# A change to a kernel

A Trainium2 kernel in raw Bass. Each change is traced through the code before it is run; then its result is given, and at the end why.

## The inputs

From the reference program:

~~~python
D_MODEL = 1024
BATCH = 1
SEQ = 256
DEPTH = 2
DEC_BATCH = 8
DEC_SEQ = 8
PAST_LEN = 1024
PAGE_SIZE = 128
D_MIX = D_MODEL
D_A = D_MIX // 2
H_A = 4
DV_A = D_A // H_A
DQK_A = DV_A // 2
D_B = D_MIX - D_A
H_B = 4
DK_B = D_B // H_B
DV_B = D_B // H_B
CONV_W = 4
CHUNK = 64
Q_BLOCK = 128
D_FF = 2816
N_EXPERTS = 8
TOP_K = 2
D_FF_E = 2816
ALPHA = (2 * DEPTH) ** 0.25
BETA_INIT = (8 * DEPTH) ** -0.25
LN_EPS = 1e-5
N_DENSE = (DEPTH + 1) // 2
N_MOE = DEPTH // 2
A_Q = 2 * H_A * DQK_A
A_K = 2 * H_A * DQK_A
A_V = H_A * DV_A
B_QKV = 3 * D_B
B_BETA = H_B
B_DECAY = H_B
B_GATE = D_B
D_IN = A_Q + A_K + A_V + B_QKV + B_BETA + B_DECAY + B_GATE
SPLIT_IDX = (A_Q, A_Q + A_K, A_Q + A_K + A_V, A_Q + A_K + A_V + B_QKV,
             A_Q + A_K + A_V + B_QKV + B_BETA, A_Q + A_K + A_V + B_QKV + B_BETA + B_DECAY)
kernel_name = 'hymba_diffattn_gdn_deepnorm_adaln_step'
~~~

The reference program's inputs, by name, type and shape:

~~~text
x_prompt: float32 [1, 256, 1024]
x_sample: float32 [8, 8, 1024]
cache_k: float32 [2, 80, 128, 4, 128]
cache_v: float32 [2, 80, 128, 4, 128]
state_conv: float32 [2, 8, 3, 1536]
state_delta: float32 [2, 8, 4, 128, 128]
page_table: int32 [8, 8]
c_prompt: float32 [1, 1024]
c_sample: float32 [8, 1024]
w_in: float32 [2, 1024, 3592]
w_out: float32 [2, 1024, 1024]
lam_params: float32 [2, 4, 64]
subln_a: float32 [2, 128]
conv_w: float32 [2, 4, 1536]
a_log: float32 [2, 4]
dt_bias: float32 [2, 4]
norm_b: float32 [2, 128]
ada_w: float32 [2, 1024, 6144]
ada_b: float32 [2, 6144]
ln1_g: float32 [2, 1024]
ln1_b: float32 [2, 1024]
ln2_g: float32 [2, 1024]
ln2_b: float32 [2, 1024]
dense_w_up: float32 [1, 1024, 5632]
dense_w_down: float32 [1, 2816, 1024]
moe_router: float32 [1, 1024, 8]
moe_router_b: float32 [1, 8]
moe_w_up: float32 [1, 8, 1024, 5632]
moe_w_down: float32 [1, 8, 2816, 1024]
~~~

## The kernel

This version passes the check below. Parts that the changes do not touch are left out, as marked.

~~~python
from contextlib import ExitStack
import math
import numpy as np
import concourse.bass as bass
from concourse import mybir
ALU = mybir.AluOpType
ACT = mybir.ActivationFunctionType
AX = mybir.AxisListType
F32 = mybir.dt.float32
I32 = mybir.dt.int32
P = 128
D = 1024
KT = D // P
# ... lines 14 to 17 left out
NTOK = SEQ + NS
DEPTH = 2
H = 4
DQK = 64
PAST = 1024
# ... lines 23 to 31 left out
ALPHA = (2 * DEPTH) ** 0.25
LN_EPS = 1e-5
NEG = -1e30
LAM_INIT = [0.8 - 0.6 * math.exp(-0.3 * l) for l in range(DEPTH)]
SLOPE = [2.0 ** (-8.0 * (h + 1) / H) for h in range(H)]
LEVELS = [1, 2, 4, 8, 16, 32, 64]
# ... lines 38 to 54 stand in the diff
C_ROW = C_LOW + 64
C_IOTA = C_ROW + 3
C_GRP = C_IOTA + NTOK
C_PAIR = C_GRP + 9
C_KQ = C_PAIR + 64
C_QV = C_KQ + 64
NC = C_QV + 8
# ... lines 62 to 79 left out
def constant_tables():
# ... lines 81 to 92 left out
    row = np.arange(P)
# ... lines 94 to 104 left out
    for qt in range(2):
        q, k = qt * P + np.arange(P)[:, None], np.arange(SEQ)[None, :]
        dp[:, qt] = np.where(q >= k, k - q, NEG)
    ds = (np.arange(PAST)[None, :] - (PAST + rt[:, None])).astype(np.float32)
# ... lines 109 to 118 left out
        self.eng, self.sem, self.n, self.extra, self.start = eng, sem, 0, 0, 0
# ... lines 120 to 128 left out
def trunk_kernel(nc, x_p, x_s, cache_k, cache_v, st_conv, st_delta, ptab, c_p, c_s, w_in, w_out, lam_p,
# ... lines 130 to 132 left out
    with ExitStack() as ctx:
        def sb(name, shape, dt=F32):
            return ctx.enter_context(nc.sbuf_tensor(name, shape, dt))
        def sem(name):
            return ctx.enter_context(nc.semaphore(name))
        ps = ctx.enter_context(nc.psum_tensor("ps", [P, 8, 512], F32))
# ... lines 139 to 142 left out
        pA = big[:, 0:12 * NTOK].rearrange("p (f t) -> p f t", t=NTOK)
# ... lines 144 to 151 left out
        mod = sb("mod", [P, DEPTH, 48, 9])
        arena = sb("arena", [P, ARENA])
        at = [0]
# ... lines 155 to 158 left out
        va = piece(3 * 512).rearrange("p (a n) -> p a n", a=3)
        vrow = piece(4 * P).rearrange("p (a n) -> p a n", a=4)
# ... lines 161 to 165 left out
        kst = piece(3 * 512).rearrange("p (a n) -> p a n", a=3)
        vecT = sb("vecT", [P, 3, P])
        siluC = sb("siluC", [P, KT, 32])
        C = sb("C", [P, NC])
# ... lines 170 to 201 left out
        oA = cut(H * NTOK).rearrange("p (h t) -> p h t", h=H)
        ptr = ptb[:, 0:4, :].rearrange("p a n -> p (a n)").rearrange("p (a n) -> p a n", a=2)
# ... lines 204 to 217 left out
        hrow = cut(3 * D).rearrange("p (a n) -> p a n", a=3)
        frow = cut(3 * D).rearrange("p (a n) -> p a n", a=3)
        XE = cut(KT * XN).rearrange("p (k t) -> p k t", k=KT)
        Sel, SelG = [cut(3 * XN).rearrange("p (a t) -> p a t", a=3) for _ in range(2)]
        GT = cut(3 * NTOK).rearrange("p (a t) -> p a t", a=3)
        silB = hT
        at[0] = 0
# ... lines 225 to 230 stand in the diff
            return t.rearrange("p (h t) -> p h t", h=H)[:, :, 0:a]
        s_tab = sem("tables_loaded")
        s_pt = sem("page_table_loaded")
        s_ones = sem("ones_written")
        s_full = [sem(f"chunk_loaded_{i}") for i in range(RING)]
        s_chunk = sem("chunk_done")
        s_vecT = sem("vectors_transposed")
        s_vec = sem("vectors_copied")
        s_xt = sem("x_transposed")
        s_silc = sem("silu_c")
# ... lines 241 to 247 stand in the diff
        s_sq = sem("ln_squared")
        s_var = sem("ln_var")
# ... lines 250 to 271 left out
        s_l2r = sem("l2_rinv")
        s_l2d = sem("l2_done")
        s_lam = sem("lambda_ready")
        s_pS = sem("p_scores")
# ... lines 276 to 281 left out
        s_pO = sem("p_out")
# ... lines 283 to 372 left out
        block = ctx.enter_context(nc.Block())
        def full(pos, e=0):
# ... lines 375 to 380 stand in the diff
        def moe_slot(p, nk, W):
            return ring[:, (POS_MLP[1] + p) % RING, 0:nk * W].rearrange("p (k n) -> p k n", n=W)
        def moe_done(p, i):
            return s_chunk, POS_MLP[1] + p + 1 + i * PAIR_POS
# ... lines 385 to 396 left out
        def wsrc(w, col):
            return w[:, bass.ds(col, CH)].rearrange("(k p) n -> p k n", p=P)
        N_TAB = [0]
        def tables(sp):
            def ld(dst, src):
                N_TAB[0] += 16
                sp.dma_start(dst, src).then_inc(s_tab, 16)
# ... lines 404 to 417 left out
            for l in range(DEPTH):
                ld(wba[:, l * KT:(l + 1) * KT, :], w_in[l][:, 3072:3080].rearrange("(k p) n -> p k n", p=P))
                ld(lamb[:, l, :], lam_p[l:l + 1].rearrange("o a b -> o (a b)").to_broadcast([P, 256]))
                ld(adt[:, 0, l, :], a_log[l:l + 1, :].to_broadcast([P, H]))
                ld(adt[:, 1, l, :], dt_bias[l:l + 1, :].to_broadcast([P, H]))
            ld(wr[:, 0:KT, :], m_r[0].rearrange("(k p) n -> p k n", p=P))
            ld(brb[:], m_rb[0:1, :].to_broadcast([P, NE]))
        N_TABLES = 16 * 26
        @block.sync
        def _(sp):
            tables(sp)
            assert N_TAB[0] == N_TABLES, N_TAB[0]
            sp.dma_start(pt_sb[:], ptab.rearrange("(o a) b -> o (a b)", o=1)).then_inc(s_pt, 16)
            def load(dst, src, pos, e=0, first=False):
# ... lines 432 to 444 stand in the diff
                        p = pos + 2 * j + part
                        load(chunk(p), wsrc(w_up, part * FF + CH * j), p, e)
                for d in range(4):
                    for n, (f0, nf) in enumerate(DN_ROWS):
                        p = pos + 2 * UP + 3 * d + n
                        load(chunk(p)[:, 0:nf, :],
                             w_dn[f0 * P:(f0 + nf) * P, CH * d:CH * (d + 1)].rearrange("(k p) n -> p k n", p=P), p, e)
                for p in range(pos + MLP_CH, pos + MLP_POS):
                    sp.wait_ge(s_chunk, p - RING + 1 + e * MLP_POS)
                    sp.sem_inc(full(p)[0], 16)
            for l in range(DEPTH):
                if l > 0:
                    sp.wait_ge(s_chunk, POS_VO[l - 1] + N_VO)
                sp.dma_start(rowb[0:24, :], st_conv[l].rearrange("s r n -> (s r) n")).then_inc(s_hist, 16)
                for c in range(N_WIN):
# ... lines 460 to 467 stand in the diff
                    sp.wait_ge(s_mB, 3 * l)
                    sp.wait_ge(s_out, 16 * 8 * l)
                def v_pages(s):
                    for p in range(NPG):
                        pg = sp.value_load(pt_sb[0:1, bass.ds(s * NPG + p, 1)], min_val=0, max_val=NPOOL - 1)
                        if l or not isinstance(s, int):
                            sp.wait_ge(s_vd, 64 * l + s * NPG + p - 7)
                        sp.dma_start(vring[:, p, :], cache_v[l, bass.ds(pg, 1)].rearrange("o k h d -> (o k) (h d)")
                                     ).then_inc(s_vf[p], 16)
                v_pages(0)
                with sp.Fori(1, NSEQ) as s:
# ... lines 479 to 481 left out
                else:
                    sp.wait_ge(s_route, 1)
                    with sp.Fori(0, PAIRS) as i:
# ... lines 485 to 487 left out
                        def slot(p, dst, src):
                            sp.wait_ge(s_chunk, POS_MLP[1] + p - RING + 1 + i * PAIR_POS)
                            sp.dma_start(dst, src.rearrange("(k p) n -> p k n", p=P)).then_inc(moe_full(p, i)[0], 16)
# ... lines 491 to 503 left out
        def _(pool):
            link = Chain(pool, s_cp)
            nc.gpsimd.memset(onesm[:], 1.0).then_inc(s_ones, 1)
            nc.gpsimd.memset(mean1[:], 1.0 / D).then_inc(s_ones, 1)
# ... lines 508 to 512 left out
            nc.gpsimd.memset(siluC[:], 0.0).then_inc(s_ones, 1)
            nc.gpsimd.memset(wba[:, DEPTH * KT:, :], 0.0).then_inc(s_ones, 1)
# ... lines 515 to 554 left out
        def _(pe):
            mm, tr = nc.tensor.matmul, nc.tensor.transpose
            def ln(n):
                for k in range(KT):
                    pe.wait_ge(s_lnin, KT * n + k + 1)
                    m = mm(ps[:, 0, 0:NTOK], mean1[:], xT[:, k, :], start=(k == 0), stop=(k == KT - 1))
                m.then_inc(s_mean, 1)
                for k in range(KT):
                    if k % 2 == 0:
                        pe.wait_ge(s_sq, 4 * n + k // 2 + 1)
                    m = mm(ps[:, 1, 0:NTOK], mean1[:], sq[:, k, :], start=(k == 0), stop=(k == KT - 1))
                m.then_inc(s_var, 1)
            def take(pos, e=0):
                pe.wait_ge(*full(pos, e))
                return chunk(pos)
# ... lines 570 to 589 left out
            def up(pos, e, nff, rhs, n):
                for j in range(UP):
# ... lines 592 to 595 left out
                    two_tiles(w, b, rhs, n).then_inc(s_chunk, 1)
                    w = take(pos + 2 * j + 1, e)
                    two_tiles(w, b + 2, rhs, n).then_inc(s_chunk, 1)
                pe.wait_ge(s_ff, nff + UP)
            def dense():
                up(POS_MLP[0], 0, 0, hT, NTOK)
                for d in range(4):
                    for i, (f0, nf) in enumerate(DN_ROWS):
# ... lines 604 to 608 left out
                        m.then_inc(s_chunk, 1 + (MLP_POS - MLP_CH if d == 3 and i == 2 else 0))
# ... lines 610 to 620 left out
            def big_slot(ci, j, i, h):
# ... lines 622 to 640 left out
                if len(halves) == 1:
                    m.then_inc(s_chunk, 1)
                elif h == 1:
                    m.then_inc(s_chunk, 2)
                elif q == 1:
                    m.then_inc(s_bh, 1)
            def small_slot(ci, cj, j, i):
# ... lines 648 to 672 left out
                if len(BIG[ci][0]) == 1:
                    m.then_inc(s_chunk, 1)
            def turn_small(cj, c, i):
                M, G = SMALL[cj]
                bank = 6 + c % 2
# ... lines 678 to 690 left out
            def down_big(ci, d, i):
# ... lines 692 to 699 left out
                m.then_inc(s_chunk, 1)
            def down_small(cj, d, i):
# ... lines 702 to 718 left out
                m.then_inc(s_chunk, 1)
# ... lines 720 to 769 left out
            for b, n in enumerate((100, 96, 64, 72)):
                m = tr(ps[:, 0, b * P:b * P + n], vrow[0:n, b, :], ident[0:n, 0:n])
            m.then_inc(s_vecT, 1)
            for k in range(KT):
                if k >= 4:
                    pe.wait_ge(s_lnin, k - 3)
                for t, (c0, nt) in enumerate(TILES):
# ... lines 777 to 809 stand in the diff
                    m = tr(ps[:, 7, 24 * f:24 * f + 24], rowb[0:24, f * P:(f + 1) * P], ident[0:24, 0:24])
                m.then_inc(s_histT, 1)
                for c in range(N_WIN):
                    w = take(POS_WIN[l] + c)
                    if c == 3:
                        pe.wait_ge(s_histc, l + 1)
                    if c >= 4:
                        pe.wait_ge(s_pev, N_WIN * l + c - 3)
                    two_tiles(w, 2 * (c % 4), hT).then_inc(s_chunk, 1)
                pe.wait_ge(s_pev, N_WIN * (l + 1))
                narrow(wba[:, l * KT:, :], 6)
                for c in range(2):
                    w = take(POS_VO[l] + c)
# ... lines 823 to 826 left out
                    m.then_inc(s_chunk, 1)
# ... lines 828 to 834 left out
                pe.wait_ge(s_pev, N_WIN * (l + 1))
# ... lines 836 to 849 left out
                units = [(h, qt) for h in range(H) for qt in range(2)]
                def scores(u):
                    h, qt = units[u]
                    nk = P * (qt + 1)
# ... lines 854 to 856 left out
                        pe.wait_ge(s_l2r, 4 * (l + 1))
                    if u >= 2:
# ... lines 859 to 871 stand in the diff
                    for kb in range(qt + 1):
                        m = tr(ps[:, 4, kb * P:(kb + 1) * P], scb[:, u % 2, kb * P:(kb + 1) * P], ident)
                    m.then_inc(s_pT, 1)
                    pe.wait_ge(s_pTc, 8 * l + u + 1)
                    if u >= 2:
                        pe.wait_ge(s_pO, 8 * l + u - 1)
                    for kb in range(qt + 1):
# ... lines 879 to 885 stand in the diff
                    def turn(n):
                        pe.wait_ge(s_kf[n % 4], 16 * (4 * g + n // 4 + 1))
# ... lines 888 to 953 left out
                def prepare(T):
                    c0, nt = TILES[T]
# ... lines 956 to 1006 left out
                def outputs(T):
                    c0, nt = TILES[T]
# ... lines 1009 to 1073 left out
                levels((2,))
                pe.wait_ge(s_g2c, 17 * l + 17)
                outputs(2)
# ... lines 1077 to 1083 stand in the diff
                h_ready(2 * l + 1)
                if l == 0:
                    dense()
                else:
                    narrow(wr, 7)
                    narrow_rows(DEPTH, 6).then_inc(s_rt, 1)
                    for t, (c0, nt) in enumerate(TILES):
                        for k in range(KT):
                            m = tr(ps[0:nt, 2 * t + k // 4, (k % 4) * P:(k % 4 + 1) * P], hT[:, k, c0:c0 + nt], ident)
                    m.then_inc(s_hrT, 1)
                    pe.wait_ge(s_sel, 1)
                    for t, (c0, nt) in enumerate(TILES):
# ... lines 1096 to 1108 left out
            for t, (c0, nt) in enumerate(TILES):
                for k in range(KT):
                    m = tr(ps[0:nt, 2 * t + k // 4, (k % 4) * P:(k % 4 + 1) * P], xT[:, k, c0:c0 + nt], ident)
                m.then_inc(s_yT, 1)
        @block.scalar
        def _(act):
            A = nc.scalar.activation
            link = Chain(act, s_ca)
            def ln_stats(n):
                for p in range(4):
                    act.wait_ge(s_xc, 4 * n + p + 1)
                    A(sq[:, 2 * p:2 * p + 2, :], xc[:, 2 * p:2 * p + 2, :], ACT.Square).then_inc(s_sq, 1)
                act.wait_ge(s_var, n + 1)
# ... lines 1122 to 1128 stand in the diff
                      bias=mod[:, l, 24 * half + k, 0:1]).then_inc(s_h, 1)
            def ln_post(n, l, half):
                ln_stats(n)
                for k in range(KT):
                    act.wait_ge(s_xn, 4 * n + k // 2 + 1)
                    c = 32 * half + 8 * l + k
                    A(xT[:, k, :], xc[:, k, :], ACT.Identity, scale=vecT[:, 2, c:c + 1],
                      bias=vecT[:, 2, c + 16:c + 17]).then_inc(s_lnin, 1)
# ... lines 1137 to 1142 left out
            cps = ps[:, 0, 3 * P:3 * P + 72]
            A(vecT[:, 0, 0:100], ps[:, 0, 0:100], ACT.Copy).then_inc(s_vec, 1)
            A(vecT[:, 1, 0:96], ps[:, 0, P:P + 96], ACT.Copy).then_inc(s_vec, 1)
# ... lines 1146 to 1163 stand in the diff
                ln_mod(4 * l, l, 0)
                act.wait_ge(s_histT, l + 1)
                A(pBs[:, :, :, 0:3], ps[:, 7, 0:288].rearrange("p (f s r) -> p f s r", f=12, r=3), ACT.Copy).then_inc(s_histc, 1)
# ... lines 1167 to 1169 left out
                for c in range(N_WIN):
                    act.wait_ge(s_chunk, POS_WIN[l] + c + 1)
                    b = 2 * (c % 4)
                    if c < 4:
                        A(pA[:, 2 * c:2 * c + 2, :], ps[:, b:b + 2, 0:NTOK], ACT.Copy,
# ... lines 1175 to 1182 left out
                    else:
                        f = 8 + 2 * (c - 10)
                        A(pA[:, f:f + 2, :], ps[:, b:b + 2, 0:NTOK], ACT.Silu).then_inc(s_pev, 1)
# ... lines 1186 to 1206 left out
                for u in range(8):
                    h, qt = u // 2, u % 2
                    nk = P * (qt + 1)
                    act.wait_ge(s_pM, 8 * l + u + 1)
                    for m_ in range(2):
                        m = A(scb[:, u % 2, 512 * m_:512 * m_ + nk], scb[:, u % 2, 512 * m_:512 * m_ + nk], ACT.Exp,
                              bias=small[:, 100 + 4 * (u % 2) + m_:101 + 4 * (u % 2) + m_],
                              accum_out=small[:, 102 + 4 * (u % 2) + m_:103 + 4 * (u % 2) + m_])
# ... lines 1215 to 1220 stand in the diff
                    A(ptr[:, u % 2, 0:nk], ps[:, 4, 0:nk], ACT.Copy).then_inc(s_pTc, 1)
                    act.wait_ge(s_pV, 8 * l + u + 1)
                    A(oA[:, h, qt * P:(qt + 1) * P], ps[:, 5 + u % 2, 0:P], ACT.Copy).then_inc(s_pO, 1)
                act.wait_ge(s_qbz, l + 1)
                def pair_q(i):
                    if l or not (isinstance(i, int) and i == 0):
                        act.wait_ge(s_sS, NPAIR * l + i)
                    for a in range(2):
                        for m_ in range(2):
                            r = slice(64 * m_, 64 * m_ + 64)
                            m = A(qbd[r, a, :, 16 * a + 8 * m_:16 * a + 8 * m_ + 8],
                                  pA[r, 0:H, bass.ds(SEQ + a * DSEQ + i * (2 * DSEQ), DSEQ)], ACT.Copy)
                    m.then_inc(s_qb, 1)
                def pair_k(i, ns):
                    g = NPAIR * l + i
                    for n in ns:
                        act.wait_ge(s_kt, 16 * g + n + 1)
                        if not (l == 0 and isinstance(i, int) and i == 0 and n < 2):
                            act.wait_ge(s_kmm, 16 * g + n - 1)
                        A(ktb[:, n % 2, :], ps[:, n % 2, :], ACT.Copy).then_inc(s_ktA, 1)
# ... lines 1241 to 1243 left out
                def pair_out(i):
# ... lines 1245 to 1248 left out
                    A(ptb[:, 0:4, :], ps[:, 5, :].rearrange("p (a n) -> p a n", a=4), ACT.Copy).then_inc(s_sTc, 1)
                    for a in range(2):
                        act.wait_ge(s_sV, 2 * g + a + 1)
                        A(ob[:, a, :], ps[:, 7 - 2 * a, 0:P], ACT.Copy).then_inc(s_ob, 1)
                    act.wait_ge(s_oT, g + 1)
                    A(oA[:, :, bass.ds(SEQ + i * (2 * DSEQ), 2 * DSEQ)].rearrange("p h (a t) -> p h a t", a=2),
                      ps[:, 6, 0:64].rearrange("p (a h t) -> p h a t", a=2, h=H), ACT.Copy).then_inc(s_sO, 1)
# ... lines 1256 to 1270 left out
                for h in range(H + 1):
                    if h < H:
                        if h >= 2:
                            act.wait_ge(s_os, H * l + h - 1)
                        A(ctmp[:, h % 2, :], oA[:, h, :], ACT.Square).then_inc(s_oq, 1)
# ... lines 1276 to 1281 left out
                def prepare(T):
                    c0, nt = TILES[T]
# ... lines 1284 to 1296 left out
                def levels(tiles):
                    nt = TILES[tiles[0]][1]
                    for v in range(3 if tiles[0] == 2 else 7):
                        for x, T in enumerate(tiles):
                            i0 = 17 * l + (14 if T == 2 else 0) + len(tiles) * v + x
                            act.wait_ge(s_g1, i0 + 1)
                            A(c3(PREP[T][10], nt)[0:nt], c3(ps[0:nt, LEVEL_BANKS[T][0], :], nt), ACT.Copy).then_inc(s_g1c, 1)
                def outputs(T):
                    c0, nt = TILES[T]
                    n = 3 * l + T
                    smp = T == 2
                    if smp:
                        act.wait_ge(s_kqS, l + 1)
                        act.wait_ge(s_g2c, 17 * l + 17)
                        A(Rsb, ps[:, 1:3, :].rearrange("p b n -> p (b n)"), ACT.Copy).then_inc(s_kqc, 1)
# ... lines 1312 to 1316 left out
                    A(rr[0:nt, :], ps[0:nt, 2, :], ACT.Copy).then_inc(s_gr, 1)
                    act.wait_ge(s_gV, n + 1)
                    A(vn[0:nt, :], ps[0:nt, 3, :], ACT.Copy).then_inc(s_gv, 1)
# ... lines 1320 to 1340 left out
                def silu(pos, e, n0, n, first):
                    for j in range(UP):
                        act.wait_ge(s_chunk, pos + 2 * j + 1 + e * MLP_POS)
# ... lines 1344 to 1346 left out
                def pack(ci, cj, i):
                    N = places(ci, cj)[3]
                    for k in range(KT):
                        act.wait_ge(s_xeT, KT * i + k + 1)
                        A(XE[:, k, 0:N], ps[:, k, 0:N], ACT.Copy).then_inc(s_xe, 1)
# ... lines 1352 to 1375 left out
                def turn_small(cj, c, i):
                    M, G = SMALL[cj]
                    bank = 6 + c % 2
# ... lines 1379 to 1390 left out
                def gate_rows(ci, cj, i):
                    act.wait_ge(*moe_done(DN_POS + 22, i))
                    A(frow[:, 0, :].rearrange("p (b n) -> p b n", b=2), ps[:, 0:2, :], ACT.Copy).then_inc(s_fr, 1)
# ... lines 1394 to 1396 left out
                    for r, nr in enumerate(blocks):
                        act.wait_ge(s_gtT, 6 * i + per * (r + 1))
                        A(GT[0:nr, r, :], ps[0:nr, banks[r], 0:NTOK], ACT.Copy).then_inc(s_gt, per)
# ... lines 1400 to 1412 left out
                else:
                    act.wait_ge(s_out, 16 * 8 * DEPTH)
                    act.wait_ge(s_hrT, 1)
                    for t, (c0, nt) in enumerate(TILES):
                        A(hrow[0:nt, t, :].rearrange("p (a n) -> p a n", a=2), ps[0:nt, 2 * t:2 * t + 2, :], ACT.Copy).then_inc(s_hr, 1)
# ... lines 1418 to 1423 left out
            for t, (c0, nt) in enumerate(TILES):
                act.wait_ge(s_yT, t + 1)
                A(yrow[0:nt, t, :].rearrange("p (a n) -> p a n", a=2), ps[0:nt, 2 * t:2 * t + 2, :], ACT.Copy).then_inc(s_y, 1)
        @block.vector
        def _(dve):
            V = nc.vector
            link = Chain(dve, s_cd)
            def ln(n):
                dve.wait_ge(s_mean, n + 1)
                for p in range(4):
                    V.tensor_tensor(xc[:, 2 * p:2 * p + 2, :], xT[:, 2 * p:2 * p + 2, :],
                                    ps[:, 0:1, 0:NTOK].to_broadcast([P, 2, NTOK]), ALU.subtract).then_inc(s_xc, 1)
                dve.wait_ge(s_rstd, n + 1)
                for p in range(4):
                    V.tensor_tensor(xc[:, 2 * p:2 * p + 2, :], xc[:, 2 * p:2 * p + 2, :],
                                    rstd[:, 0:1, :].to_broadcast([P, 2, NTOK]), ALU.mult).then_inc(s_xn, 1)
            def seqs(t):
                return t.rearrange("p k (s r) -> p k s r", r=DSEQ)
            def per_seq(l, f0, nf):
# ... lines 1443 to 1455 stand in the diff
                t = seqs(ctmp[:, :, 0:NS])
                dve.wait_ge(s_lnin, KT * (4 * l + 2 * half + 1) + k0)
                link(V.tensor_tensor(t, seqs(src[:, :, SEQ:NTOK]), per_seq(l, g0, 2), ALU.mult))
                V.tensor_tensor(xT[:, k0:k0 + 2, SEQ:], xT[:, k0:k0 + 2, SEQ:], ctmp[:, :, 0:NS], ALU.add).then_inc(s_lnin, 2)
            for k in range(KT):
# ... lines 1461 to 1478 stand in the diff
                    m = V.tensor_reduce(lamw[:, a:a + 1], ctmp[:, 0, 0:64], AX.X, ALU.add)
                    if a == 0:
# ... lines 1481 to 1484 left out
                link(V.tensor_scalar(lamc[:, l, 0:1], lamw[:, 4:5], -LAM_INIT[l], None, ALU.add))
                link(V.scalar_tensor_tensor(out=lamc[:, l, 1:2], in0=C[:, C_ROW + 2:C_ROW + 3], scalar=lamc[:, l, 0:1],
# ... lines 1487 to 1493 stand in the diff
                for f in range(12):
                    dve.wait_ge(s_pev, N_WIN * l + 5 + f // 2)
# ... lines 1496 to 1500 left out
                    wc = lambda i: vecT[:, 1, 48 * l + 12 * i + f:48 * l + 12 * i + f + 1]
                    V.tensor_scalar(out_p, pB[:, f, 0:SEQ], wc(0), None, ALU.mult)
                    link(V.tensor_scalar(out_s, smp[:, :, 0:DSEQ], wc(0), None, ALU.mult))
                    for i in range(1, CW):
                        m = V.scalar_tensor_tensor(out=out_p, in0=pB[:, f, i:i + SEQ], scalar=wc(i), in1=out_p, op0=ALU.mult, op1=ALU.add)
                        m = V.scalar_tensor_tensor(out=out_s, in0=smp[:, :, i:i + DSEQ], scalar=wc(i), in1=out_s, op0=ALU.mult, op1=ALU.add)
# ... lines 1507 to 1522 left out
                for c in range(2):
                    dve.wait_ge(s_chunk, POS_VO[l] + c + 1)
# ... lines 1525 to 1533 left out
                V.tensor_copy(kst[0:NS, 2, :], ps[0:NS, 2, :]).then_inc(s_kst, 1)
# ... lines 1535 to 1541 left out
                link(V.tensor_scalar(small[:, 36:48], small[:, 36:48], 1.0, None, ALU.add))
                link(V.reciprocal(small[:, 36:48], small[:, 36:48]))
                link(V.scalar_tensor_tensor(out=small[:, 24:36], in0=small[:, 24:36], scalar=0.0, in1=small[:, 48:60],
                                            op0=ALU.max, op1=ALU.add))
                link(V.tensor_tensor(u, u, bc3(small[:, 60:64]), ALU.mult))
                V.tensor_scalar(small[:, 24:36], small[:, 24:36], -1.0, None, ALU.mult).then_inc(s_bt, 1)
                def p_max(uu):
                    h, qt = uu // 2, uu % 2
                    nk = P * (qt + 1)
                    dve.wait_ge(s_pS, 8 * l + uu + 1)
                    if uu >= 2:
# ... lines 1553 to 1559 stand in the diff
                                    AX.X, ALU.max, negate=True).then_inc(s_pM, 1)
                def p_probs(uu):
                    nk = P * (uu % 2 + 1)
                    b = 102 + 4 * (uu % 2)
                    dve.wait_ge(s_pE, 8 * l + uu + 1)
                    link(V.reciprocal(small[:, b:b + 2], small[:, b:b + 2]))
                    link(V.tensor_scalar(small[:, b + 1:b + 2], small[:, b + 1:b + 2], lamc[:, l, 0:1], None, ALU.mult))
                    p1, p2 = scb[:, uu % 2, 0:nk], scb[:, uu % 2, 512:512 + nk]
                    link(V.tensor_scalar(p1, p1, small[:, b:b + 1], None, ALU.mult))
                    V.scalar_tensor_tensor(out=p1, in0=p2, scalar=small[:, b + 1:b + 2], in1=p1, op0=ALU.mult, op1=ALU.add).then_inc(s_pA, 1)
                p_max(0)
# ... lines 1571 to 1577 stand in the diff
                    if l or not (isinstance(i, int) and i == 0):
                        dve.wait_ge(s_sT, g)
                    V.scalar_tensor_tensor(out=scb[:, 0, 0:PAST], in0=dS[:], scalar=C[:, C_ROW:C_ROW + 1],
                                           in1=ps[:, 2:4, :].rearrange("p a n -> p (a n)"), op0=ALU.mult, op1=ALU.add)
                    link(V.scalar_tensor_tensor(out=scb[:, 0, PAST:PAST + NS], in0=dN[:, bass.ds(i, 1), :].rearrange("p o n -> p (o n)"),
                                                scalar=C[:, C_ROW:C_ROW + 1], in1=ps[:, 4, 0:NS], op0=ALU.mult, op1=ALU.add))
# ... lines 1584 to 1588 left out
                    if l or not (isinstance(i, int) and i == 0):
# ... lines 1590 to 1611 left out
                def prepare(T):
                    c0, nt = TILES[T]
# ... lines 1614 to 1650 left out
                def right_side(T):
                    c0, nt = TILES[T]
# ... lines 1653 to 1670 left out
                def sample_states():
# ... lines 1672 to 1684 left out
                    V.tensor_tensor(c3(oG, nt), c3(ps[:, 4, :], nt), c3(qd, nt), ALU.add).then_inc(s_goa, 1)
# ... lines 1686 to 1693 left out
                def mix(T):
                    c0, nt = TILES[T]
# ... lines 1696 to 1698 left out
                    V.scalar_tensor_tensor(out=mixT[:, 4:8, c0:c0 + nt], in0=c3(oG, nt), scalar=vecT[:, 0, 98 + l:99 + l],
                                           in1=pA[:, 8:12, c0:c0 + nt], op0=ALU.mult, op1=ALU.mult).then_inc(s_mB, 1)
# ... lines 1701 to 1716 left out
                    m = V.tensor_copy(kqp[:, h, 0:NSEQ, 8:16], c3(qd, NS)[:, h, :].rearrange("p (s t) -> p s t", t=DSEQ))
                m.then_inc(s_kq, 1)
                right_side(2)
# ... lines 1720 to 1726 stand in the diff
                ln(4 * l + 1)
                ln_mod(4 * l + 2, l, 1)
                dve.wait_ge(s_xa, 2 * l + 2)
                def swiglu(pos, e, n0, n, js):
                    for j in js:
                        dve.wait_ge(s_sil, n0 + j + 1)
                        dve.wait_ge(s_chunk, pos + 2 * j + 2 + e * MLP_POS)
# ... lines 1734 to 1795 left out
                def pair(i, final=False):
# ... lines 1797 to 1801 left out
                    for k in range(KT):
                        dve.wait_ge(s_cb, KT * i + k + 1)
                        dve.wait_ge(s_fa, KT * (i + 1))
                        V.tensor_tensor(mixT[:, k, :], mixT[:, k, :], ps[:, k, 0:NTOK], ALU.add).then_inc(s_fa, 1)
                if l == 0:
                    swiglu(POS_MLP[0], 0, 0, NTOK, range(UP))
                    for d in range(4):
                        dve.wait_ge(s_chunk, POS_MLP[0] + 2 * UP + 3 * d + 3)
                        residual(ps[:, 2 * d:2 * d + 2, :], 2 * d, l, 1)
                else:
                    dve.wait_ge(s_nar, DEPTH + 1)
# ... lines 1813 to 1859 left out
                    V.tensor_scalar(order[:], small[:, 16:24], -1.0, None, ALU.add).then_inc(s_route, 1)
# ... lines 1861 to 1866 left out
                    V.tensor_tensor(cls[:], small[:, 32:40], small[:, 40:48], ALU.add).then_inc(s_route, 1)
                    dve.wait_ge(s_out, 16 * 8 * DEPTH)
# ... lines 1869 to 1903 left out
~~~

## The check

Each version is built for the chip and then run in the instruction-level simulator with its race detector on. The run must end, and the outputs must be finite and agree with the reference within bounds. A version can fail by a data race, a semaphore race, a deadlock, NaN or inf, wrong values, a read of memory that it has not written, or a refusal by the build. The simulator fills memory that was never written with NaN and refuses most reads of bytes that still belong to an earlier tile.

## Change 1, to the kernel above

~~~diff
--- before.py
+++ after.py
@@ -38,17 +38,20 @@
 TILES = [(0, 128), (128, 128), (256, 64)]
 RING = 6
 CH = 256
-ADA_CH = 6 * D // CH
+ADA_EARLY = 2 * D // CH
+ADA_LATE = 4 * D // CH
 WIN_COLS = [0, 256, 512, 768] + [1536 + 256 * j for j in range(6)] + [3080, 3336]
 N_WIN = len(WIN_COLS)
-N_VO = 6
+N_VO = 6 + ADA_LATE
 UP = FF // CH
 DN_ROWS = [(0, 8), (8, 8), (16, 6)]
 MLP_CH = 2 * UP + 4 * len(DN_ROWS)
 MLP_POS = 36
-POS_WIN = [2 * ADA_CH, 2 * ADA_CH + N_WIN + N_VO + MLP_POS]
+POS_WIN = [2 * ADA_EARLY, 2 * ADA_EARLY + N_WIN + N_VO + MLP_POS]
 POS_VO = [p + N_WIN for p in POS_WIN]
 POS_MLP = [p + N_VO for p in POS_VO]
+POS_ADA = [p + 2 for p in POS_VO]
+POS_WO = [p + 2 + ADA_LATE for p in POS_VO]
 C_ID, C_TRI, C_TRIS, C_SAME, C_LEV = 0, 128, 256, 320, 384
 C_SEQM = C_LEV + 7 * 128
 C_LOW = C_SEQM + 8
@@ -225,6 +228,7 @@
         ffS = piece(FT * P).rearrange("p (f t) -> p f t", f=FT)
         silS, ffr = [piece(512) for _ in range(2)]
         sil = kst[:, :, :].rearrange("p a n -> p (a n)")[:, 0:4 * NTOK].rearrange("p (b a t) -> p b a t", b=2, a=2)
+        mrow = vrow.rearrange("p a n -> p (a n)").rearrange("p (a n) -> p a n", a=2)
         ident = C[:, C_ID:C_ID + P]
         tri = C[:, C_TRI:C_TRI + P]
         def c3(t, a):
@@ -241,7 +245,6 @@
         s_adE = sem("mod_rows")
         s_adT = sem("mod_turned")
         s_modev = sem("mod_copied")
-        s_mod = sem("mod_ready")
         s_lnin = sem("ln_input")
         s_mean = sem("ln_mean")
         s_xc = sem("ln_centered")
@@ -375,6 +378,15 @@
             return s_full[pos % RING], 16 * (pos // RING + 1) + e * (16 * MLP_POS // RING)
         def chunk(pos):
             return ring[:, pos % RING, :].rearrange("p (k n) -> p k n", n=CH)
+        def ada_chunk(n):
+            if n < 2 * ADA_EARLY:
+                return n // ADA_EARLY, n % ADA_EARLY, n
+            l, c = divmod(n - 2 * ADA_EARLY, ADA_LATE)
+            return l, ADA_EARLY + c, POS_ADA[l] + c
+        def mods(l, half=0, gate=False):
+            if half == 0 and not gate:
+                return s_modev, ADA_EARLY * (l + 1)
+            return s_modev, 2 * ADA_EARLY + ADA_LATE * l + (4 if half == 0 else 16 if gate else 12)
         def moe_full(p, i):
             n = POS_MLP[1] + p
             return s_full[n % RING], 16 * (n // RING + 1) + i * (16 * PAIR_POS // RING)
@@ -432,13 +444,9 @@
                 if not first:
                     sp.wait_ge(s_chunk, pos - RING + 1 + e * MLP_POS)
                 sp.dma_start(dst, src).then_inc(full(pos)[0], 16)
-            for c in range(RING):
-                load(chunk(c), wsrc(ada_w[0], CH * c), c, first=True)
-            for l in range(DEPTH):
-                with sp.Fori(1 if l == 0 else 0, ADA_CH // RING) as i:
-                    for c in range(RING):
-                        sp.wait_ge(s_chunk, ADA_CH * l + c - RING + 1 + i * RING)
-                        sp.dma_start(chunk(c), wsrc(ada_w[l], i * (RING * CH) + CH * c)).then_inc(s_full[c], 16)
+            for n in range(2 * ADA_EARLY):
+                l, c, pos = ada_chunk(n)
+                load(chunk(pos), wsrc(ada_w[l], CH * c), pos, first=n < RING)
             def mlp(w_up, w_dn, pos, e=0):
                 for j in range(UP):
                     for part in range(2):
@@ -460,8 +468,11 @@
                     load(chunk(POS_WIN[l] + c), wsrc(w_in[l], WIN_COLS[c]), POS_WIN[l] + c)
                 for c in range(2):
                     load(chunk(POS_VO[l] + c), wsrc(w_in[l], 1024 + CH * c), POS_VO[l] + c)
+                for c in range(ADA_EARLY, ADA_EARLY + ADA_LATE):
+                    p = POS_ADA[l] + c - ADA_EARLY
+                    load(chunk(p), wsrc(ada_w[l], CH * c), p)
                 for c in range(4):
-                    load(chunk(POS_VO[l] + 2 + c), wsrc(w_out[l], CH * c), POS_VO[l] + 2 + c)
+                    load(chunk(POS_WO[l] + c), wsrc(w_out[l], CH * c), POS_WO[l] + c)
                 if l == 0:
                     sp.wait_ge(s_pt, 16)
                 else:
@@ -777,33 +788,33 @@
                     m = tr(ps[:, 1 + k % 4, c0:c0 + nt], xrow[0:nt, t, k * P:(k + 1) * P], ident[0:nt, 0:nt])
                 m.then_inc(s_xt, 1)
             pe.wait_ge(s_silc, 1)
-            def turn_mod(c, n):
+            def ada_rows(n, bank):
+                w = take(ada_chunk(n)[2])
+                if n >= 2:
+                    pe.wait_ge(s_adE, n - 1)
+                for k in range(KT):
+                    g = 32 * (k % 4)
+                    m = mm(ps[g:g + 32, bank, 0:CH], siluC[:, k, :], w[:, k, :], start=(k < 4), stop=(k >= 4))
+                m.then_inc(s_chunk, 1)
+            def ada_turn(n, bank, c0, free):
                 pe.wait_ge(s_adE, n + 1)
-                if not (isinstance(n, int) and n < 2):
-                    pe.wait_ge(s_modev, n - 1)
+                if free:
+                    pe.wait_ge(s_modev, free)
                 for o in range(2):
-                    m = mm(ps[:, 5 * (c % 2), 16 * o:16 * o + 9], kst[:, c % 2, o * P:(o + 1) * P], C[:, C_GRP:C_GRP + 9],
+                    m = mm(ps[:, bank, c0 + 16 * o:c0 + 16 * o + 9], mrow[:, n % 2, o * P:(o + 1) * P], C[:, C_GRP:C_GRP + 9],
                            start=True, stop=True)
                 m.then_inc(s_adT, 1)
-            def ada(i):
-                for c in range(RING):
-                    n = i * RING + c
-                    pe.wait_ge(s_full[c], 16 + 16 * i)
-                    if c >= 2 or not isinstance(i, int):
-                        pe.wait_ge(s_adE, n - 1)
-                    for k in range(KT):
-                        g = 32 * (k % 4)
-                        m = mm(ps[g:g + 32, 6 + c % 2, 0:CH], siluC[:, k, :], chunk(c)[:, k, :], start=(k < 4), stop=(k >= 4))
-                    m.then_inc(s_chunk, 1)
-                    if c >= 1 or not isinstance(i, int):
-                        turn_mod((c - 1) % RING, n - 1)
-            ada(0)
-            with pe.Fori(1, DEPTH * ADA_CH // RING) as i:
-                ada(i)
-            turn_mod(RING - 1, DEPTH * ADA_CH - 1)
-            pe.wait_ge(s_modev, DEPTH * ADA_CH)
+            for n in range(2 * ADA_EARLY):
+                ada_rows(n, 6 + n % 2)
+                if n >= 1:
+                    ada_turn(n - 1, 5, 0, n - 1)
+                if n == 4:
+                    ln(0)
+            ada_turn(2 * ADA_EARLY - 1, 5, 0, 2 * ADA_EARLY - 1)
+            pe.wait_ge(s_modev, 2 * ADA_EARLY)
             for l in range(DEPTH):
-                ln(4 * l)
+                if l > 0:
+                    ln(4 * l)
                 h_ready(2 * l)
                 pe.wait_ge(s_hist, 16 * (l + 1))
                 for f in range(12):
@@ -859,13 +870,16 @@
                         pe.wait_ge(s_pM, 8 * l + u - 1)
                     for m_ in range(2):
                         r = slice(64 * m_, 64 * m_ + 64)
-                        m = mm(ps[:, 2 * (u % 2) + m_, 0:nk], pA[r, h, qt * P:(qt + 1) * P],
+                        m = mm(ps[:, u % 2, 256 * m_:256 * m_ + nk], pA[r, h, qt * P:(qt + 1) * P],
                                pA[r, 4 + h, 0:nk], start=True, stop=True)
                     m.then_inc(s_pS, 1)
                 scores(0)
                 for u, (h, qt) in enumerate(units):
                     if u + 1 < 8:
                         scores(u + 1)
+                    n = 2 * ADA_EARLY + ADA_LATE * l + 2 * u
+                    ada_rows(n, 2)
+                    ada_rows(n + 1, 3)
                     pe.wait_ge(s_pA, 8 * l + u + 1)
                     if u >= 1:
                         pe.wait_ge(s_pTc, 8 * l + u)
@@ -879,7 +893,10 @@
                         m = mm(ps[:, 5 + u % 2, 0:P], va[:, kb, h * P:(h + 1) * P], ptr[:, u % 2, kb * P:(kb + 1) * P],
                                start=(kb == 0), stop=(kb == qt))
                     m.then_inc(s_pV, 1)
+                    ada_turn(n, 7, 0, n)
+                    ada_turn(n + 1, 7, 32, 0)
                 pe.wait_ge(s_pO, 8 * (l + 1))
+                pe.wait_ge(s_modev, 2 * ADA_EARLY + ADA_LATE * (l + 1))
                 def pair_scores(i):
                     g = NPAIR * l + i
                     early = l == 0 and isinstance(i, int) and i == 0
@@ -1077,7 +1094,7 @@
                 pe.wait_ge(s_mB, 3 * (l + 1))
                 pe.wait_ge(s_mA, H * (l + 1))
                 for c in range(4):
-                    w = take(POS_VO[l] + 2 + c)
+                    w = take(POS_WO[l] + c)
                     two_tiles(w, 2 * c, mixT).then_inc(s_chunk, 1)
                 ln(4 * l + 1)
                 ln(4 * l + 2)
@@ -1122,7 +1139,9 @@
                 link(A(lnv[:], ps[:, 1, 0:NTOK], ACT.Ln, bias=cols[:, 0:1]))
                 A(rstd[:, 0, :], lnv[:], ACT.Exp, scale=-0.5).then_inc(s_rstd, 1)
             def ln_mod(n, l, half):
-                ln_stats(n)
+                if n > 0:
+                    ln_stats(n)
+                act.wait_ge(*mods(l, half))
                 for k in range(KT):
                     act.wait_ge(s_xn, 4 * n + k // 2 + 1)
                     A(hT[:, k, 0:SEQ], xc[:, k, 0:SEQ], ACT.Identity, scale=mod[:, l, 24 * half + 8 + k, 0:1],
@@ -1146,18 +1165,16 @@
             A(vecT[:, 2, 0:64], ps[:, 0, 2 * P:2 * P + 64], ACT.Copy).then_inc(s_vec, 1)
             link(A(siluC[:, :, 0:1], cps[:, 0:8].rearrange("p (k o) -> p k o", o=1), ACT.Silu))
             A(siluC[:, :, 1:9], cps[:, 8:72].rearrange("p (s k) -> p k s", k=8), ACT.Silu).then_inc(s_silc, 1)
-            def mod_rows(i):
-                for c in range(RING):
-                    n = i * RING + c
-                    act.wait_ge(s_chunk, n + 1)
-                    if c >= 2 or not isinstance(i, int):
-                        act.wait_ge(s_adT, n - 1)
-                    A(kst[:, c % 2, 0:CH], ps[:, 6 + c % 2, 0:CH], ACT.Copy).then_inc(s_adE, 1)
-            mod_rows(0)
-            with act.Fori(1, DEPTH * ADA_CH // RING) as i:
-                mod_rows(i)
+            def mod_rows(n, bank):
+                act.wait_ge(s_chunk, ada_chunk(n)[2] + 1)
+                if n >= 2:
+                    act.wait_ge(s_adT, n - 1)
+                A(mrow[:, n % 2, :], ps[:, bank, 0:CH], ACT.Copy).then_inc(s_adE, 1)
+            for n in range(2 * ADA_EARLY):
+                mod_rows(n, 6 + n % 2)
+                if n == 4:
+                    ln_stats(0)
             for l in range(DEPTH):
-                act.wait_ge(s_mod, 2 * (l + 1))
                 act.wait_ge(s_vec, 3)
                 act.wait_ge(s_lam, 3 * l + 1)
                 A(lamw[:, 2:4], lamw[:, 0:2], ACT.Exp).then_inc(s_lam, 1)
@@ -1215,6 +1232,9 @@
                         if m_ == 0:
                             link(m)
                     m.then_inc(s_pE, 1)
+                    n = 2 * ADA_EARLY + ADA_LATE * l + 2 * u
+                    mod_rows(n, 2)
+                    mod_rows(n + 1, 3)
                     act.wait_ge(s_pT, 8 * l + u + 1)
                     if u >= 2:
                         act.wait_ge(s_pV, 8 * l + u - 1)
@@ -1443,13 +1463,17 @@
                 m = mod[:, l, f0:f0 + nf, 1:9].rearrange("p k (s o) -> p k s o", o=1)
                 return m.to_broadcast([P, nf, NSEQ, DSEQ])
             def ln_mod(n, l, half):
-                ln(n)
+                if n > 0:
+                    ln(n)
+                dve.wait_ge(*mods(l, half))
                 dve.wait_ge(s_xn, 4 * (n + 1))
                 link(V.tensor_tensor(seqs(hT[:, :, SEQ:]), seqs(xc[:, :, SEQ:]), per_seq(l, 24 * half + 8, 8), ALU.mult))
                 V.tensor_tensor(seqs(hT[:, :, SEQ:]), seqs(hT[:, :, SEQ:]), per_seq(l, 24 * half, 8), ALU.add).then_inc(s_hs, 1)
                 V.tensor_scalar(xT[:], xT[:], ALPHA, None, ALU.mult).then_inc(s_xa, 1)
             def residual(src, k0, l, half):
                 g0 = 24 * half + 16 + k0
+                if k0 == 0:
+                    dve.wait_ge(*mods(l, half, True))
                 for o in range(2):
                     V.scalar_tensor_tensor(out=xT[:, k0 + o, 0:SEQ], in0=src[:, o, 0:SEQ], scalar=mod[:, l, g0 + o, 0:1],
                                            in1=xT[:, k0 + o, 0:SEQ], op0=ALU.mult, op1=ALU.add)
@@ -1461,18 +1485,18 @@
                 dve.wait_ge(s_xt, k + 1)
                 V.tensor_copy(xT[:, k, :], ps[:, 1 + k % 4, 0:NTOK]).then_inc(s_lnin, 1)
             dve.wait_ge(s_vec, 3)
-            for l in range(DEPTH):
-                with dve.Fori(0, ADA_CH // RING) as i:
-                    for c in range(RING):
-                        dve.wait_ge(s_adT, ADA_CH * l + c + 1 + i * RING)
-                        b = vecT[:, 0, bass.ds(48 * l + 2 * c + i * (2 * RING), 2)].rearrange("p (a o) -> p a o", o=1)
-                        V.tensor_tensor(mod[:, l, bass.ds(2 * c + i * (2 * RING), 2), :],
-                                        ps[:, 5 * (c % 2), 0:32].rearrange("p (a n) -> p a n", a=2)[:, :, 0:9],
-                                        b.to_broadcast([P, 2, 9]), ALU.add).then_inc(s_modev, 1)
-                dve.wait_ge(s_modev, ADA_CH * (l + 1))
-                for half in range(2):
-                    f = 24 * half + 8
-                    V.tensor_scalar(mod[:, l, f:f + 8, :], mod[:, l, f:f + 8, :], 1.0, None, ALU.add).then_inc(s_mod, 1)
+            def mod_add(n, bank, c0):
+                l, c, _ = ada_chunk(n)
+                dve.wait_ge(s_adT, n + 1)
+                V.scalar_tensor_tensor(out=mod[:, l, 2 * c:2 * c + 2, :],
+                                       in0=ps[:, bank, c0:c0 + 32].rearrange("p (a n) -> p a n", a=2)[:, :, 0:9],
+                                       scalar=1.0 if c // 4 in (1, 4) else 0.0,
+                                       in1=vecT[:, 0, 48 * l + 2 * c:48 * l + 2 * c + 2].rearrange("p (a o) -> p a o", o=1).to_broadcast([P, 2, 9]),
+                                       op0=ALU.add, op1=ALU.add).then_inc(s_modev, 1)
+            for n in range(2 * ADA_EARLY):
+                if n == 4:
+                    ln(0)
+                mod_add(n, 5, 0)
             for l in range(DEPTH):
                 for a in range(2):
                     link(V.tensor_tensor(ctmp[:, 0, 0:64], lamb[:, l, 128 * a:128 * a + 64], lamb[:, l, 128 * a + 64:128 * a + 128], ALU.mult))
@@ -1487,7 +1511,6 @@
                                             in1=C[:, C_ROW + 1:C_ROW + 2], op0=ALU.mult, op1=ALU.add))
                 V.tensor_scalar(lamw[:, 5:6], vecT[:, 0, 96 + l:97 + l], 1.0 - LAM_INIT[l], None, ALU.mult).then_inc(s_lam, 1)
                 dve.wait_ge(s_lam, 3 * l + 3)
-                dve.wait_ge(s_mod, 2 * (l + 1))
                 ln_mod(4 * l, l, 0)
                 dve.wait_ge(s_histc, l + 1)
                 link(V.memset(pB[:, :, 0:3], 0.0))
@@ -1553,7 +1576,7 @@
                         dve.wait_ge(s_pT, 8 * l + uu - 1)
                     for m_ in range(2):
                         m = V.scalar_tensor_tensor(out=scb[:, uu % 2, 512 * m_:512 * m_ + nk], in0=dP[:, qt, 0:nk], scalar=SLOPE[h],
-                                                   in1=ps[:, 2 * (uu % 2) + m_, 0:nk], op0=ALU.mult, op1=ALU.add)
+                                                   in1=ps[:, uu % 2, 256 * m_:256 * m_ + nk], op0=ALU.mult, op1=ALU.add)
                     link(m)
                     V.tensor_reduce(small[:, 100 + 4 * (uu % 2):102 + 4 * (uu % 2)],
                                     scb[:, uu % 2, 0:1024].rearrange("p (a n) -> p a n", a=2)[:, :, 0:nk],
@@ -1571,7 +1594,13 @@
                 for uu in range(8):
                     if uu + 1 < 8:
                         p_max(uu + 1)
+                    n = 2 * ADA_EARLY + ADA_LATE * l + 2 * uu
+                    if uu > 0:
+                        mod_add(n - 2, 7, 0)
+                        mod_add(n - 1, 7, 32)
                     p_probs(uu)
+                mod_add(n, 7, 0)
+                mod_add(n + 1, 7, 32)
                 def pair(i):
                     g = NPAIR * l + i
                     dve.wait_ge(s_sS, g + 1)
@@ -1720,7 +1749,7 @@
                 sample_states()
                 mix(2)
                 for c in range(4):
-                    dve.wait_ge(s_chunk, POS_VO[l] + 2 + c + 1)
+                    dve.wait_ge(s_chunk, POS_WO[l] + c + 1)
                     if c == 0:
                         dve.wait_ge(s_xa, 2 * l + 1)
                     residual(ps[:, 2 * c:2 * c + 2, :], 2 * c, l, 0)
~~~

### Trace

1. Hunks in order.
- Constants: `ADA_EARLY`=8, `ADA_LATE`=16, `N_VO`=22, `POS_WIN`=[16,86], `POS_VO`=[28,98], `POS_ADA`=[30,100], `POS_WO`=[46,116], `POS_MLP`=[50,120].
- `mrow`: a new view of `vrow`, [P,2,256].
- `s_mod` is removed. `ada_chunk` and `mods` are added.
- SP: 16 early loads, 16 late loads per layer, `w_out` at `POS_WO`.
- PE: `ada_rows` (banks 6/7 early, 2/3 late), `ada_turn` (bank 5 early, bank 7 late), `ln(0)` at n=4, scores in banks 0/1, and a new `s_modev` wait.
- ACT: `mod_rows`, early `ln_stats(0)`, `mods` waits.
- DVE: `mod_add`, early `ln(0)`, `mods` waits, `p_max` on banks 0/1.

2. Ring positions. Positions run 0..15 early, 16..27 `w_in`, 28..29 V, 30..45 late, 46..49 `w_out`, 50..85 MLP, and 86 starts layer 1. Each is consumed by PE in that order with one `s_chunk` increment. `POS_MLP[1]` = 120 equals the old 48+12+6+36+12+6 = 120. `POS_MLP[0]` % 6 moves from 0 to 2, and `full(pos)` is general in `pos`. SP loads position 49 after `s_chunk` ≥ 44, reached inside the prompt attention loop, which needs no `v_pages`. No cycle arises there.

3. Counts in `mods`. `ada_chunk(8)` = (1,0,8), `ada_chunk(16)` = (0,8,30), `ada_chunk(47)` = (1,23,115). Gate of half 0 is rows 16..23, c = 8..11, so 16+16l+4. Half 1 shift and scale are c = 12..19, giving +12, and its gate c = 20..23 gives +16. The scale rows are c = 4..7 and 16..19, so `c // 4 in (1, 4)` matches the removed `+1.0`. The arithmetic agrees.

4. `mrow` over `vrow`. PE reads `vrow` in the transposes that end in `s_vecT`. ACT's first `mrow` write waits `s_chunk` ≥ 1, a later matmul. The Trainium skill (PSUM — Partial Sum Buffer) states that matmuls start and complete in program order, so the write follows the reads. Slot n % 2 is rewritten after `s_adT` ≥ n−1, and read after `s_adE` ≥ n+1. Other uses of `vrow` are left out.

5. Early loop. `ada_turn(n, 5, 0, n)` waits `s_modev` ≥ n, so `mod_add(n-1)` has left bank 5. For n=0 `free` is 0. The last DVE read of PSUM before it is the `xT` copy of banks 1..4, which never touches bank 5. Cycle at n=4? PE issues rows(4), turn(3), then `ln(0)`. The mean needs only `s_lnin` 1..8. DVE does `mod_add` 0..3 and then `ln(0)`, and ACT does `mod_rows` 0..4 and then `ln_stats(0)`. `mod_rows(4)` needs `s_adT` ≥ 3, already issued. The chain `s_mean`, `s_xc`, `s_sq`, `s_var`, `s_rstd` resolves without deadlock.

6. Banks 0/1 for early `ln(0)`. The mean overwrites bank 0, which ACT read for `vecT` and `siluC`. `pe.wait_ge(s_silc, 1)` covers the silu, and rows(2) waits `s_adE` ≥ 1. DVE waits `s_vec` ≥ 3 before `mod_add(0)`, and turn(1) waits `s_modev` ≥ 1, so the `vecT` copies are done too. The variance in bank 1 follows `s_lnin` ≥ 8.

7. Scores. Both halves of unit u sit in bank u % 2, columns 0..255 and 256..511, each with `start=True, stop=True`, so nothing accumulates across them. Reuse waits `s_pM` ≥ 8l+u−1. Safe.

8. Banks 2/3 late. rows(n) waits `s_adE` ≥ n−1, meaning ACT has copied rows(n−2), which has the same parity and so the same bank. For n=16 the earlier users of banks 2/3 must be finished. The `kst` copy from bank 2 comes before `p_max(0)` on DVE. rows(16) comes after `scores(0)` and `scores(1)` with only `s_adE` and `full` waits printed, and those scores carry no `s_pM` wait. The old `scores(1)` wrote banks 2/3 at the same point, but part of that guard lies in lines left out, so no verdict rests on it.

9. Bank 7 late, PE side, u=0, n=16. `ada_turn(16, 7, 0, 16)` waits `s_adE` ≥ 17 and `s_modev` ≥ 16, writes columns 0..8 and 16..24, and raises `s_adT` to 17. `ada_turn(17, 7, 32, 0)` waits `s_adE` ≥ 18 only, since `free` is 0. It writes columns 32..40 and 48..56 of bank 7 on all 128 partitions and raises `s_adT` to 18.

10. Bank 7 late, DVE side. At uu=1, n=18, `mod_add(16, 7, 0)` waits `s_adT` ≥ 17 and reads `ps[:, 7, 0:32]`. Is that read ordered against turn(17)'s matmuls? The count 17 comes from turn(16) alone. Before it on DVE stand `p_probs(0)` and `p_max(2)`, which waits `s_pS` ≥ 3 and `s_pT` ≥ 1. `s_pT` = 1 comes from the transposes of u=0, issued before the turns.

11. The `s_pS` wait needs its place on PE. `scores(0)` precedes the loop, u=0 issues `scores(1)`, and u=1 issues `scores(2)` as its first act. So `s_pS` = 3 is raised by a matmul issued after turn(16) and turn(17) of u=0. With in-order matmul completion, `p_max(2)` passing means turn(17) is complete. The suspicion of step 10 closes for uu=1. In general `p_max(uu+1)` waits for `scores(uu+1)`, issued in PE trip uu, after the turns of trip uu−1. This holds for uu = 1..6. The reverse hazard closes too: turn(n) of trip u waits `s_modev` ≥ n, so `mod_add(n-1)` is done.

12. The last trips lose that guard. At uu=7, `uu + 1 < 8` is false and no `p_max` runs. DVE goes from `p_probs(6)` to `mod_add(28, 7, 0)`, which waits `s_adT` ≥ 29, from turn(28) of PE trip 6. `p_max(7)` waited for `scores(7)`, issued at the start of trip 6, before those turns. Nothing orders the read against turn(29), which follows turn(28) directly. Its `s_adE` ≥ 30 is already met, because ACT's `mod_rows(29, 3)` precedes the `s_pTc` copy that PE waited for. DVE is parked on `s_adT` ≥ 29 and starts reading bank 7 while turn(29) may be writing it. After the loop, `mod_add(30, 7, 0)` waits `s_adT` ≥ 31 and stands in the same relation to turn(31). The columns differ, 0..24 against 32..56, but the bank and quadrants are the same. The Trainium skill (PSUM — Partial Sum Buffer) states that a different address in the same bank and quadrant still collides, and that the guard must be by bank and quadrant.

13. Remaining places. After the loop PE waits `s_modev` ≥ 32+16l, which frees bank 7 for the sample attention and implies `s_adE` for banks 2/3. Cycle in the loop? rows(n) of trip u needs `mod_rows(n-2)` from ACT trip u−1, which needs `s_adT` ≥ n−3 from trip u−2. `mod_add(n-2)` needs the turns of trip uu−1, which need from DVE only `p_probs(uu-1)` and earlier adds. All resolve. `mod_add` has one PSUM tensor input, which is legal. The `s_mod` waits are replaced by `mods(l, half)`.

14. Weighing. Values, counts and ring positions agree, and no deadlock appears. The one fault on the printed lines is the VectorE read of bank 7 in `mod_add(28, 7, 0)` and `mod_add(30, 7, 0)`, with no semaphore ordering it against the TensorE writes of `ada_turn(n + 1, 7, 32, 0)`. The missing order is present on every schedule and is first met in trip 7 of layer 0. The forecast is a PSUM bank conflict reported as a data race; a pass would need the detector to judge by address only.

Verdict before the run: it fails with a data race (chance of passing: 22 in 100).

### Result

The version failed with a data race.

~~~text
PsumBankConflict: PSUM bank conflict (core 0): PE WRITE(ps) and the earlier PE WRITE(ps) both use PSUM bank 0, partitions 0-31, and nothing orders them: the earlier instruction is PE instruction #500 and engine PE is only synchronized with PE instructions through #499. PSUM collision: two Tensor Engine matmuls from different row tiles (stationary operands at SBUF partitions 0 and 64, tiling mode 64x128) write the same PSUM bank quadrant (partitions 0-127 and 0-127) without ordering. The PE array runs different row tiles of one tiling mode concurrently; on trn2 this is NRT error 1004 (PSUM_COLLISION) at 4 or more fp32 columns per matmul and silently wrong sums at 1-2 columns.
Prior Instruction I-2894 :  PE Matmult wait:S[l2_rinv]>=4 out=[dt.float32@ps_set:[[4096, 128], [1, 128]]] in=[dt.float32@big_set+1280:[[8016, 64], [1, 128]], dt.float32@big_set:[[8016, 64], [1, 128]]] start_tensor_calc=True stop_tensor_calc=True tile_size=(64, 128) tile_position=(0, 0) 
Current Instruction I-2895 :  PE Matmult out=[dt.float32@ps_set+256:[[4096, 128], [1, 128]]] in=[dt.float32@big_set+514304:[[8016, 64], [1, 128]], dt.float32@big_set+513024:[[8016, 64], [1, 128]]] start_tensor_calc=True stop_tensor_calc=True tile_size=(64, 128) tile_position=(64, 0)  update:S[p_scores]++1
~~~

## Trying a fix

The message names two PE writes to bank 0: instruction I-2894 at tile position (0, 0), columns 0 to 127, and I-2895 at (64, 0), from column 256. They are the `m_` = 0 and 1 matmuls of `scores(0)`, which read `pA` partitions 0 and 64. The change's `ps[:, u % 2, 256 * m_:256 * m_ + nk]` put both row tiles in one bank; queue order does not separate them. The old line gave each its own bank. A repair can restore that while leaving banks 2 and 3 to `ada_rows`: bank `m_`, column half `u % 2`. Consecutive units then share banks, so `scores(u)` must wait for `p_max(u - 1)`, count 8l+u. The bank 7 race of step 12 would follow, so the first late `mod_add` must wait for both turns.

~~~diff
--- before.py
+++ after.py
@@ -867,9 +867,9 @@
                         pe.wait_ge(s_tailc, l + 1)
                         pe.wait_ge(s_l2r, 4 * (l + 1))
-                    if u >= 2:
-                        pe.wait_ge(s_pM, 8 * l + u - 1)
+                    if u >= 1:
+                        pe.wait_ge(s_pM, 8 * l + u)
                     for m_ in range(2):
                         r = slice(64 * m_, 64 * m_ + 64)
-                        m = mm(ps[:, u % 2, 256 * m_:256 * m_ + nk], pA[r, h, qt * P:(qt + 1) * P],
+                        m = mm(ps[:, m_, 256 * (u % 2):256 * (u % 2) + nk], pA[r, h, qt * P:(qt + 1) * P],
                                pA[r, 4 + h, 0:nk], start=True, stop=True)
                     m.then_inc(s_pS, 1)
@@ -1488,5 +1488,5 @@
             def mod_add(n, bank, c0):
                 l, c, _ = ada_chunk(n)
-                dve.wait_ge(s_adT, n + 1)
+                dve.wait_ge(s_adT, n + (2 if bank == 7 and c0 == 0 else 1))
                 V.scalar_tensor_tensor(out=mod[:, l, 2 * c:2 * c + 2, :],
                                        in0=ps[:, bank, c0:c0 + 32].rearrange("p (a n) -> p a n", a=2)[:, :, 0:9],
@@ -1577,5 +1577,5 @@
                     for m_ in range(2):
                         m = V.scalar_tensor_tensor(out=scb[:, uu % 2, 512 * m_:512 * m_ + nk], in0=dP[:, qt, 0:nk], scalar=SLOPE[h],
-                                                   in1=ps[:, uu % 2, 256 * m_:256 * m_ + nk], op0=ALU.mult, op1=ALU.add)
+                                                   in1=ps[:, m_, 256 * (uu % 2):256 * (uu % 2) + nk], op0=ALU.mult, op1=ALU.add)
                     link(m)
                     V.tensor_reduce(small[:, 100 + 4 * (uu % 2):102 + 4 * (uu % 2)],
~~~

Each score bank now receives one row tile, and the `s_pM` wait keeps the next unit's writes off a bank that `p_max` reads. `p_max(u)` needs only earlier PE trips, so no cycle appears. The late `mod_add` waits for both turns of its trip, and neither turn needs that add. What remains is a hidden fault in left-out lines: earlier users of banks 2, 3 or 7, or another use of the `vrow` space. A pass is likelier than not. Chance of passing: 77 in 100.

The patched version passed the check.

The run confirms that the patched version passes the check; it was not run on a chip. The patch cures the bank 0 fault: each row tile writes its own bank. It keeps the early and late split and gives up the overlap of `scores(u + 1)` with `p_max(u)`, since both now use the same banks. The `s_adT` hunk was not tested alone, so the bank 7 race is not proven by a run.

## Why change 1 failed

The deciding rule is in the message and in the Trainium skill (PSUM — Partial Sum Buffer): different row tiles may not access one bank at the same time, and software must order them. Disjoint columns do not help. The original kernel was protected by `2 * (u % 2) + m_`.

A chip would be harmed too (not run): each matmul writes more than the 4 fp32 columns at which that page gives its error.

The trace in hindsight. The outcome was reached by a wrong cause. Step 12 decided it, on `mod_add(28, 7, 0)` against `ada_turn(n + 1, 7, 32, 0)`. The run stopped earlier, so no run showed that race. It is likely real, and the patched version closes it with its `s_adT` wait.

Step 7, "Safe", is false: the two halves share a bank across row tiles. Step 14, "The one fault on the printed lines", is false: `scores(0)` of layer 0 fails first.

Step 2, "Each is consumed by PE in that order with one `s_chunk` increment", is false for the end of the MLP range: the positions from `MLP_CH` up to `MLP_POS` carry no chunk, and the last matmul of `dense` adds `1 + (MLP_POS - MLP_CH)` for them. This does not bear on the fault.

Steps 4 and 8 rested on left-out lines. The patched version keeps `mrow` over `vrow` and the late `ada_rows` in banks 2 and 3, and the check found no fault in either.

To carry over. When a change packs two matmul outputs into one PSUM bank, check the start partitions of their operands. Matmuls from different row tiles (here 0 and 64) of one tiling mode that write the same quadrants need separate banks, or a wait or an explicit drain between them, even with disjoint columns and `start=True` on each.
